# A change to a kernel

A Trainium2 kernel in Tile. Each change is traced through the code before it is run; then its result is given, and at the end why.

## The inputs

From the reference program:

~~~python
D_MODEL = 1024
BATCH = 1
SEQ = 2048
DEPTH = 1
DEC_BATCH = 1
DEC_SEQ = 64
PAST_LEN = 512
CHUNK = 64
D_A = D_MODEL
D_B = D_MODEL
D_MIX = D_A + D_B
CONV_A_W = 3
CONV_B_W = 4
SSM_HEADDIM = 64
SSM_HEADS = D_B // SSM_HEADDIM
SSM_GROUPS = 4
D_STATE = 128
D_XBC = D_B + 2 * SSM_GROUPS * D_STATE
SPLITS = [D_A, D_A, D_A, D_A, D_B, D_XBC, SSM_HEADS]
D_IN_PROJ = sum(SPLITS)
EPS = 1e-5
kernel_name = "hybrid_shortconv_ssd_stream_step"
_first_inputs = setup_inputs
_narrow_inputs = setup_inputs
~~~

The reference program's inputs, by name, type and shape:

~~~text
x_prompt: float32 [1, 2048, 1024]
x_sample: float32 [1, 64, 1024]
state_conv_a: float32 [1, 1, 2, 1024]
state_conv_b: float32 [1, 1, 3, 2048]
state_ssm: float32 [1, 1, 16, 64, 128]
c_prompt: float32 [1, 1024]
c_sample: float32 [1, 1024]
w_mod: float32 [1, 1024, 3072]
b_mod: float32 [1, 3072]
norm_in_w: float32 [1, 1024]
w_in: float32 [1, 1024, 7184]
conv_a_w: float32 [1, 3, 1024]
norm_a_w: float32 [1, 1024]
conv_b_w: float32 [1, 4, 2048]
conv_b_b: float32 [1, 2048]
dt_bias: float32 [1, 16]
a_log: float32 [1, 16]
d_skip: float32 [1, 16]
norm_b_w: float32 [1, 1024]
w_out: float32 [1, 2048, 1024]
norm_f_w: float32 [1024]
~~~

## The kernel

This version passes the check below. Parts that the changes do not touch are left out, as marked.

~~~python
from contextlib import ExitStack
import concourse.bass as bass
import concourse.tile as tile
from concourse import mybir
from concourse._compat import with_exitstack
F32 = mybir.dt.float32
F32R = mybir.dt.float32r
AF = mybir.ActivationFunctionType
ALU = mybir.AluOpType
D = 1024
NP_TOK = 2048
NS_TOK = 64
NTOK = NP_TOK + NS_TOK
KT = D // 128
NCH = 17
NH = 16
EPS = 1e-5
BLOCKS = [(0, 384, 0), (384, 384, 0), (768, 512, 0), (1280, 384, 0), (1664, 384, 64)]
# ... lines 19 to 27 left out
):
    nc = tc.nc
    PE, ACT, DVE, POOL, SP = nc.tensor, nc.scalar, nc.vector, nc.gpsimd, nc.sync
    x_prompt, x_sample = x_prompt[0], x_sample[0]
    w_mod, w_in, w_out = w_mod[0], w_in[0], w_out[0]
# ... lines 33 to 35 left out
    def pool(stack, name, bufs=1, **kw):
        return stack.enter_context(tc.tile_pool(name=name, bufs=bufs, **kw))
# ... lines 38 to 40 left out
    va_d = dram.tile([NCH, 128, 8, 128], F32, tag="va_d", name="va_d")
    r_d = dram.tile([NCH * NH, 128], F32, tag="r_d", name="r_d")
    g_d = dram.tile([2, D], F32, tag="g_d", name="g_d")
# ... lines 44 to 46 left out
    ident, umask = cst[:, 0:128], cst[:, 128:256]
# ... lines 48 to 53 left out
    cvec = const.tile([128, 2, KT], F32, tag="cvec", name="cvec")
# ... lines 55 to 59 left out
    mhalf = const.tile([128, 1], F32, tag="mhalf", name="mhalf")
    stats = pool(ctx, "stats", bufs=4)
# ... lines 62 to 71 left out
    def rsqrt_mean(ss, n, out):
        ms = stats.tile([128, 1], F32, tag="ms", name="ms")
        DVE.tensor_scalar(out=ms[:n], in0=ss, scalar1=1.0 / D, scalar2=EPS, op0=ALU.mult, op1=ALU.add)
        POOL.tensor_tensor(out=out, in0=ms[:n], in1=mhalf[:n], op=ALU.pow)
    wo = {}
    def phase_project():
# ... lines 78 to 80 left out
        hhi, hlo = [None] * KT, [None] * KT
        def open_h(name, ks):
            big = pool(hstack, name, side="right", reuse_waits="tile")
            for k in ks:
# ... lines 85 to 87 left out
        def bank(no=None):
            if no is None:
                no = ring.pop(0)
                ring.append(no)
            return psum.tile([128, 512], F32, tag=f"bank{no}", name=f"bank{no}")
        for no in range(8):
            bank(no)
        wp = pool(stack, "wp", bufs=1, reuse_waits="tile")
        wring = {"raw": [0, 1], "whi": [0, 1, 2, 3], "wlo": [0, 1, 2, 3]}
        def wtile(kind, shape, dtype, name):
            no = wring[kind].pop(0)
            wring[kind].append(no)
            return wp.tile(shape, dtype, tag=f"{kind}{no}", name=name)
        bp = pool(stack, "bp", bufs=2, reuse_waits="tile")
        def load_w(col, n=128):
            raw = wtile("raw", [128, KT, 128], F32, "raw")
            SP.dma_start(out=raw[:, :, 0:n], in_=w_in[:, col:col + n].rearrange("(k p) f -> p k f", p=128))
            return raw
        def split(raw, hi, lo):
            ACT.copy(out=hi, in_=raw)
            DVE.tensor_tensor(out=lo, in0=raw, in1=hi.bitcast(F32), op=ALU.subtract)
        def split_w(raw):
            hi = wtile("whi", [128, KT, 128], F32R, "whi")
            lo = wtile("wlo", [128, KT, 128], F32R, "wlo")
            split(raw, hi, lo)
            return hi, lo
        open_h("ha", range(4))
        start = ExitStack()
        xp = pool(start, "xp", bufs=7, reuse_waits="tile")
        mods = ExitStack()
# ... lines 118 to 124 stand in the diff
        def load_x(blk):
            b0, npr, nsm = blk
            parts = [(i * 128, 128, x_prompt[b0 + i * 128:b0 + (i + 1) * 128, :]) for i in range(npr // 128)]
            if nsm:
                parts.append((npr, nsm, x_sample))
            out = []
            for off, n, src in parts:
                t = xp.tile([128, D], F32, tag="xt", name="xt")
# ... lines 133 to 148 stand in the diff
                PE.transpose(pt[:, off:off + n], t[:n, k * 128:(k + 1) * 128], ident[:n, :n])
            return pt
        def make_h(blk, k, pt):
            b0, npr, nsm = blk
            h32 = bp.tile([128, 512], F32, tag="acc", name="h32")
            for s, o, n in ((0, 0, npr), (1, npr, nsm)):
                if n:
                    ACT.activation(out=hhi[k][:, b0 + o:b0 + o + n], in_=pt[:, o:o + n], func=AF.Identity,
                                   scale=scol[:, k, s:s + 1], bias=bcol[:, k, s:s + 1])
                    DVE.tensor_scalar(out=h32[:, o:o + n], in0=pt[:, o:o + n], scalar1=scol[:, k, s:s + 1],
                                      scalar2=bcol[:, k, s:s + 1], op0=ALU.mult, op1=ALU.add)
# ... lines 160 to 162 left out
        def load_piece(g, j):
            t = mp.tile([128, 2, 512], F32, tag="praw", name="praw", bufs=8)
            SP.dma_start(out=t, in_=w_mod.rearrange("(p k) n -> p k n", k=KT)[:, 2 * j:2 * j + 2, g * 512:(g + 1) * 512])
            return t
        def mod_native(pieces):
            ps = bank()
            for j, raw in enumerate(pieces):
                for i in range(2):
                    kk = 2 * j + i
                    PE.matmul(ps[0:2, :], cvec[:, :, kk], raw[:, i, :], start=(kk == 0), stop=(kk == KT - 1))
            return ps
        def mod_group(pieces):
            ps = bank()
            for j, raw in enumerate(pieces):
                hi = mp.tile([128, 2, 512], F32R, tag="phi", name="phi", bufs=3)
                lo = mp.tile([128, 2, 512], F32R, tag="plo", name="plo", bufs=3)
                split(raw, hi, lo)
                for i in range(2):
                    kk = 2 * j + i
                    PE.matmul(ps[0:4, :], cw[:, kk, 0:4], hi[:, i, :], start=(kk == 0), stop=False)
                    PE.matmul(ps[0:4, :], cw[:, kk, 2:6], lo[:, i, :], start=False, stop=(kk == KT - 1))
            return ps
        def mod_half(half, ps2, r):
            pm = bank()
            pm4 = pm[:, 0:8 * r].rearrange("p (a k s) -> p a k s", a=2, s=r)
            for a, ps in enumerate(ps2):
                mrow = mp.tile([4, 512], F32, tag="mrow", name="mrow")
                ACT.copy(out=mrow[0:r], in_=ps[0:r, :])
                for j in range(4):
                    PE.transpose(pm4[:, a, j, :], mrow[0:r, j * 128:(j + 1) * 128], ident[0:r, 0:r])
            m = stats.tile([128, 2, 4, 4], F32, tag="mcol", name="mcol", bufs=1)
            ks = slice(4 * half, 4 * half + 4)
            DVE.tensor_copy(out=m[:, :, :, 0:r], in_=pm4)
            if r == 4:
                DVE.tensor_tensor(out=m[:, :, :, 0:2], in0=m[:, :, :, 0:2], in1=m[:, :, :, 2:4], op=ALU.add)
            for a, col in ((0, bcol), (1, scol)):
                bm = ini[:, 64 + 8 * a + 4 * half:68 + 8 * a + 4 * half].unsqueeze(2).to_broadcast([128, 4, 2])
                DVE.tensor_tensor(out=col[:, ks, :], in0=m[:, a, :, 0:2], in1=bm, op=ALU.add)
            nin = par[:, 120 + 4 * half:124 + 4 * half].unsqueeze(2).to_broadcast([128, 4, 2])
            DVE.scalar_tensor_tensor(out=scol[:, ks, :], in0=scol[:, ks, :], scalar=1.0, in1=nin, op0=ALU.add, op1=ALU.mult)
        def project(w, blk, ps=None, ks=range(KT)):
# ... lines 204 to 206 left out
            hi, lo = w
# ... lines 208 to 217 left out
        def conv(row, wcol, taps, o, n):
            acc = bp.tile([128, 512], F32, tag="acc", name="acc")
# ... lines 220 to 224 left out
        def xbc_tile(t):
# ... lines 226 to 233 left out
            def evac(i, ps):
# ... lines 235 to 246 left out
                acc = conv(row, lambda k: cb_w(k, t), 4, b0, n)
# ... lines 248 to 298 left out
                out = bp.tile([128, 512], F32, tag="acc" if alt else "out", name="va_out", bufs=2 if alt else 3)
# ... lines 300 to 303 left out
                        DVE.tensor_copy(out=mix["va"][:, 7, 0:nsm], in_=out[:, npr:npr + nsm])
# ... lines 305 to 315 left out
        def dt_parts():
# ... lines 317 to 328 left out
            def split_dt():
                raw, w = held["raw"], held["w"]
# ... lines 331 to 343 left out
            def softplus():
# ... lines 345 to 347 left out
                pt = [bank(), bank()]
                for c in range(NCH):
                    n = 128 if c < 16 else 64
                    PE.transpose(pt[c // 12][:n, (c % 12) * 32:(c % 12) * 32 + 32], dtT[:, c * 128:c * 128 + n], ident[0:32, 0:32])
                DVE.memset(raw_t[:, 16, :], 0.0)
                for b, c0, c1, n in ((0, 0, 12, 128), (1, 12, 16, 128), (1, 16, 17, 64)):
                    v = pt[b][:, 0:384].rearrange("p (c w) -> p c w", w=32)[:n, c0 - 12 * b:c1 - 12 * b, :]
                    DVE.tensor_tensor(out=raw_t[:n, c0:c1, :], in0=v[:, :, 0:16],
                                      in1=bias[:n].unsqueeze(1).to_broadcast([n, c1 - c0, NH]), op=ALU.add)
                    DVE.tensor_tensor(out=raw_t[:n, c0:c1, :], in0=v[:, :, 16:32], in1=raw_t[:n, c0:c1, :], op=ALU.add)
# ... lines 358 to 360 left out
                DVE.tensor_scalar(out=q, in0=e, scalar1=2.0, scalar2=None, op0=ALU.add)
                DVE.reciprocal(out=q, in_=q)
                DVE.tensor_tensor(out=e, in0=e, in1=q, op=ALU.mult)
                DVE.tensor_tensor(out=q, in0=e, in1=e, op=ALU.mult)
                DVE.tensor_scalar(out=sr, in0=q, scalar1=2.0 / 15, scalar2=2.0 / 13, op0=ALU.mult, op1=ALU.add)
                for m in (11, 9, 7, 5, 3, 1):
                    DVE.tensor_tensor(out=sr, in0=sr, in1=q, op=ALU.mult)
                    DVE.tensor_scalar(out=sr, in0=sr, scalar1=2.0 / m, scalar2=None, op0=ALU.add)
                DVE.tensor_tensor(out=e, in0=e, in1=sr, op=ALU.mult)
                DVE.scalar_tensor_tensor(out=flat(dt_t), in0=flat(raw_t), scalar=0.0, in1=flat(e), op0=ALU.max, op1=ALU.add)
                DVE.tensor_scalar(out=av, in0=av, scalar1=-1.0, scalar2=None, op0=ALU.mult)
                DVE.tensor_tensor(out=raw_t, in0=dt_t, in1=av.unsqueeze(1).to_broadcast([128, NCH, NH]), op=ALU.mult)
                DVE.memset(raw_t[64:128, 16, :], 0.0)
                held["da"] = raw_t
            def decays():
                da = flat(held["da"])
                pc, pl = bank(), bank()
                PE.matmul(pc[:, 0:nn], umask, da, start=True, stop=True)
                PE.matmul(pl[:, 0:nn], ones, da, start=True, stop=True)
# ... lines 380 to 383 left out
            def turn():
                pt = bank()
                at = row_tile([128, 3, 128], "acum_t", True)
                for j, n in enumerate((128, 128, 16)):
                    PE.transpose(pt[:n, j * 128:(j + 1) * 128], flat(acum)[:, j * 128:j * 128 + n], ident)
                DVE.tensor_copy(out=at[:, 0:2, :], in_=pt[:, 0:256].rearrange("p (j t) -> p j t", t=128))
                DVE.tensor_copy(out=at[0:16, 2, :], in_=pt[0:16, 256:384])
                SP.dma_start(out=r_d[0:256, :].rearrange("(j p) t -> p j t", p=128), in_=at[:, 0:2, :])
                SP.dma_start(out=r_d[256:272, :], in_=at[0:16, 2, :])
            return load, split_dt, project_dt, softplus, decays, turn
        gate_held = {}
        def gate_load(i):
            g, j = i // 4, i % 4
# ... lines 397 to 418 stand in the diff
        def turn_state():
            it = gate_held["state"]
            ot = wtile("whi", [128, 8, 128], F32, "ssm_t")
            for hf in range(2):
                pt = bank()
                for j in range(4):
# ... lines 425 to 431 stand in the diff
        xs = load_x(BLOCKS[0])
        pieces = {0: [load_piece(0, j) for j in range(4)], 2: [load_piece(2, j) for j in range(4)]}
        o = 0
        for ap in (conv_a_w[0], norm_a_w, conv_b_w[0], conv_b_b, norm_b_w, norm_in_w):
            n = ap.shape[0] * ap.shape[1] // 128
            SP.dma_start(out=rows[o:o + n, :], in_=tile_rows(ap))
            o += n
        SP.dma_start(out=irow[0:16, :], in_=tile_rows(state_conv_a[0, 0]))
        SP.dma_start(out=irow[16:64, :], in_=tile_rows(state_conv_b[0, 0]))
        SP.dma_start(out=irow[64:80, :], in_=tile_rows(b_mod)[0:16, :])
        raws = {0: load_w(work[0][0])}
        pieces[1] = [load_piece(1, j) for j in range(4)]
        raws[1] = load_w(work[1][0])
        pieces[3] = [load_piece(3, j) for j in range(4)]
        POOL.memset(ones, 1.0)
        POOL.memset(mhalf, -0.5)
        POOL.memset(cw[:, :, 4:6].bitcast(F32), 0.0)
# ... lines 449 to 455 stand in the diff
        pt = bank()
        PE.transpose(pt[:, 0:128], rows, ident)
        PE.transpose(pt[:, 128:208], irow, ident[0:80, 0:80])
        DVE.tensor_copy(out=par, in_=pt[:, 0:128])
        DVE.tensor_copy(out=ini, in_=pt[:, 128:208])
        ws = {0: split_w(raws[0])}
# ... lines 462 to 499 stand in the diff
                if last and f == 1:
                    ws[NW] = split_w(raws.pop(NW))
        start.close()
        rpa = pool(stack, "rpa", bufs=1, reuse_waits="tile")
        rpb = pool(hstack, "rpb", bufs=2, side="right", reuse_waits="tile")
        def row_tile(shape, name, first):
# ... lines 506 to 541 stand in the diff
            order = (3, 2, 1, 0, 7, 6, 5, 4)
            for kn, k in enumerate(order):
                for (b0, npr, nsm), ps in zip(BLOCKS, pss):
                    n = npr + nsm
                    for q, (a, h) in enumerate(((hi, hhi), (hi, hlo), (lo, hhi))):
                        PE.matmul(ps[:, 0:n], a[:, k, :], h[k][:, b0:b0 + n],
                                  start=(kn == 0 and q == 0), stop=(kn == KT - 1 and q == 2))
            hstack.close()
            wop = pool(ctx, "wop", side="right", reuse_waits="tile")
            for k in reversed(range(16)):
                wo[k] = (wop.tile([128, D], F32R, tag=f"woh{k}", name=f"woh{k}"),
                         wop.tile([128, D], F32R, tag=f"wol{k}", name=f"wol{k}"))
            mix["sp1"] = pool(ctx, "sp1", side="right", reuse_waits="tile")
            raw_o = {}
            for kind in ("whi", "wlo"):
                wring[kind].pop()
            kinds = ["raw", "raw"] + ["whi", "wlo"] * 3
            def load_o(k):
                raw_o[k] = wtile(kinds[k % 8], [128, D], F32, "wo_raw")
                SP.dma_start(out=raw_o[k], in_=w_out[k * 128:(k + 1) * 128, :])
            prefetch(FIRST, 0)
            for k in range(8):
                load_o(k)
            decay(FIRST, 0)
# ... lines 566 to 577 stand in the diff
    mix = {}
    loads, held, vb_of = {}, {}, {}
    CHUNKS = [16] + list(range(16))
    FIRST = CHUNKS[0]
    def split_wo(k, raw):
        hi, lo = wo[k]
        nw = na_w(k) if k < 8 else nb_w(k - 8)
        ACT.activation(out=hi, in_=raw, func=AF.Copy, scale=nw)
        DVE.scalar_tensor_tensor(out=lo, in0=raw, scalar=nw, in1=hi.bitcast(F32), op0=ALU.mult, op1=ALU.subtract)
    def ntok(c):
        return 128 if c < 16 else 64
    def prefetch(c, hf):
        p = mix["sp1"]
        if c < 16:
            xb = p.tile([128, 8, 128], F32, tag="xb", name="xb", bufs=2)
            SP.dma_start(out=xb, in_=xb_d[c, :, hf])
            rb = p.tile([128, 8, 128], F32, tag="rb", name="rb")
            SP.dma_start(out=rb, in_=r_d[c * 16 + hf * 8:c * 16 + hf * 8 + 8, :].partition_broadcast(128))
            loads[c, hf] = [xb, rb]
            return
        xb = p.tile([128, 16, NS_TOK], F32, tag="xb", name="xb", bufs=2)
        rb = p.tile([128, 16, NS_TOK], F32, tag="rb", name="rb")
        lt = p.tile([128, 16, NS_TOK], F32, tag="lt", name="lt", bufs=2)
        SP.dma_start(out=rb, in_=r_d[256:272, 0:NS_TOK].partition_broadcast(128))
        SP.dma_start(out=xb, in_=xb_d[c, :, :, :, 0:NS_TOK].rearrange("p h s t -> p (h s) t"))
        for h in range(2):
            q = slice(8 * h, 8 * h + 8)
            loads[c, h] = [xb[:, q, :], rb[:, q, :]]
            held[c, h] = lt[:, q, :]
    def prefetch_z(c, hf):
        n = ntok(c)
        zt = mix["sp"].tile([128, 4, 128], F32, tag="zt", name="zt", bufs=2)
        SP.dma_start(out=zt[:, :, 0:n], in_=z_d[c, :, hf * 4:hf * 4 + 4, 0:n])
        loads[c, hf].append(zt)
    def decay(c, hf):
        n, h0 = ntok(c), hf * 8
        rb = loads[c, hf][1]
        if c == 16:
            lt = held[c, hf]
        else:
            lt = mix["sp1"].tile([128, 8, 128], F32, tag="lt", name="lt", bufs=2)
        for h in range(8):
            ACT.activation(out=lt[:n, h, 0:n], in_=rb[:n, h, 0:n], func=AF.Relu, scale=-1.0,
                           bias=acum[:n, c, h0 + h:h0 + h + 1])
        ACT.activation(out=lt[:n, :, 0:n], in_=lt[:n, :, 0:n], func=AF.Exp, scale=-1.0)
        held[c, hf] = lt
    def phase_mix():
        stack = ExitStack()
        psum = pool(stack, "ps2", bufs=5, space=bass.MemoryType.PSUM, reuse_waits="tile")
        sp = mix["sp"] = pool(stack, "sp", bufs=1, reuse_waits="tile")
        def bank(tag):
            return psum.tile([128, 512], F32, tag=tag, name=tag, bufs=5 if tag == "sd" else 3)
        def prefetch_va(c):
            va = sp.tile([128, 8, 128], F32, tag="va", name="va")
            SP.dma_start(out=va[:, :, 0:ntok(c)], in_=va_d[c, :, :, 0:ntok(c)])
            return va
        def prefetch_x(c):
            xr = sp.tile([128, D], F32, tag="xr", name="xr", bufs=2)
            SP.dma_start(out=xr[:ntok(c)], in_=x_prompt[c * 128:c * 128 + 128, :] if c < 16 else x_sample)
            return xr
# ... lines 638 to 646 left out
        def ssd1(c, hf):
# ... lines 648 to 673 left out
        def ssd2(c, hf):
            n = ntok(c)
            xb = loads[c, hf][0]
            lt, et, bc, xd, xe = held[c, hf]
            py, ps = bank("sd"), bank("sd")
            py4 = py.rearrange("p (s t) -> p s t", t=128)
            po4 = None
            for j in range(4):
                for e in range(2):
                    PE.matmul(py4[64 * e:64 * e + 64, j, 0:n], xd[:n, 2 * j + e, :], lt[:n, 2 * j + e, 0:n],
                              start=True, stop=True)
            if c:
                po4 = bank("sd").rearrange("p (s t) -> p s t", t=128)
                for j in range(4):
                    PE.matmul(po4[:, j, 0:n], state[:, hf, j * 128:(j + 1) * 128], xb[:, 6 + j // 2, 0:n],
                              start=True, stop=True)
            for g in range(2):
                PE.matmul(ps[:, g * 256:(g + 1) * 256], bc[:n, g, :],
                          xe[:n, 4 * g:4 * g + 4, :].rearrange("p h q -> p (h q)"), start=True, stop=True)
            held[c, hf] = et, py4, po4, ps
        def join1(c, hf):
            n = ntok(c)
            xb = loads[c, hf][0]
            et, py4, po4, ps = held[c, hf]
            yt = sp.tile([128, 4, 128], F32, tag="yt", name="yt", bufs=2)
            for j in range(4):
                DVE.scalar_tensor_tensor(out=yt[:, j, 0:n], in0=xb[:, j, 0:n], scalar=dcol[:, 4 * hf + j:4 * hf + j + 1],
                                         in1=py4[:, j, 0:n], op0=ALU.mult, op1=ALU.add)
            if c:
                DVE.tensor_tensor(out=et[:, :, 0:n], in0=po4[:, :, 0:n], in1=et[:, :, 0:n], op=ALU.mult)
                DVE.tensor_tensor(out=yt[:, :, 0:n], in0=yt[:, :, 0:n], in1=et[:, :, 0:n], op=ALU.add)
            held[c, hf] = yt, ps
        def join2(c, hf):
            n, h0 = ntok(c), hf * 8
            yt, ps = held.pop((c, hf))
            zt = loads.pop((c, hf))[2]
            if hf == 0:
                vb_of[c] = sp.tile([128, 8, 128], F32, tag="vb", name="vb")
            st = state[:, hf, :]
            if c:
                DVE.tensor_tensor(out=st.rearrange("p (h q) -> p h q", q=64), in0=st.rearrange("p (h q) -> p h q", q=64),
                                  in1=cdec[:, c, h0:h0 + 8].unsqueeze(2).to_broadcast([128, 8, 64]), op=ALU.mult)
                DVE.tensor_tensor(out=st, in0=ps, in1=st, op=ALU.add)
            else:
                DVE.tensor_copy(out=st, in_=ps)
            DVE.tensor_tensor(out=vb_of[c][:, 4 * hf:4 * hf + 4, 0:n], in0=yt[:, :, 0:n], in1=zt[:, :, 0:n], op=ALU.mult)
        def store_state(dst):
            for hf in range(2):
                ot = sp.tile([128, 4, 128], F32, tag="yt", name="ssm_out", bufs=2)
                pt = bank("sd")
                for j in range(4):
                    PE.transpose(pt[:, j * 128:(j + 1) * 128], state[:, hf, j * 128:(j + 1) * 128], ident)
                ACT.copy(out=ot, in_=pt.rearrange("p (j t) -> p j t", t=128))
                SP.dma_start(out=dst[0, 0].rearrange("(t e) q n -> (e q) t n", e=2)[:, 4 * hf:4 * hf + 4, :], in_=ot)
        def split_act(v, n, tag):
            hl = sp.tile([128, 2, 8, 128], F32R, tag=tag, name=tag)
            ACT.copy(out=hl[:, 0, :, 0:n], in_=v[:, :, 0:n])
            return hl
        def split_dve(v, n, hl, tag):
            DVE.tensor_tensor(out=hl[:, 1, :, 0:n], in0=v[:, :, 0:n], in1=hl[:, 0, :, 0:n].bitcast(F32), op=ALU.subtract)
            ACT.activation(out=v[:, :, 0:n], in_=v[:, :, 0:n], func=AF.Square)
            sq = stats.tile([128, 128], F32, tag="sq" + tag, name="sq" + tag, bufs=1)
            DVE.tensor_reduce(out=sq[:, 0:n], in_=v[:, :, 0:n].rearrange("p s t -> p t s"),
                              axis=mybir.AxisListType.X, op=ALU.add)
            return sq
        def inv_rms(sq, n, tag):
            pr = bank("sd")
            PE.matmul(pr[:n, 0:1], sq[:, 0:n], ones[:, 0:1], start=True, stop=True)
            r = stats.tile([128, 1], F32, tag=tag, name=tag, bufs=2)
            rsqrt_mean(pr[:n, 0:1], n, r[:n])
            return r
        def out_mm(hl, k0, c, nn):
            n = ntok(c)
            ps = bank("mm")
            for k in range(8):
                hi, lo = wo[k0 + k]
                for i, (a, w) in enumerate(((0, hi), (0, lo), (1, hi))):
                    PE.matmul(ps[:n], hl[:, a, k, 0:n], w[:, nn * 512:(nn + 1) * 512],
                              start=(k == 0 and i == 0), stop=(k == 7 and i == 2))
            return ps
        def take_a(c, ps, r):
            n = ntok(c)
            t = sp.tile([128, 512], F32, tag="t", name="t", bufs=2)
            ACT.activation(out=t[:n], in_=ps[:n], func=AF.Copy, scale=r[:n])
            return t
        def take_b(c, nn, t, ps, r, xr, ss):
            n, s = ntok(c), slice(nn * 512, (nn + 1) * 512)
            DVE.scalar_tensor_tensor(out=t[:n], in0=ps[:n], scalar=r[:n], in1=t[:n], op0=ALU.mult, op1=ALU.add)
            DVE.tensor_tensor(out=t[:n], in0=t[:n], in1=gate[:n, s], op=ALU.mult)
            DVE.tensor_tensor(out=xr[:n, s], in0=xr[:n, s], in1=t[:n], op=ALU.add)
            ACT.activation(out=t[:n], in_=xr[:n, s], func=AF.Square, accum_out=ss[:n, nn:nn + 1])
        def finish(c, xr, ss):
            n = ntok(c)
            DVE.tensor_tensor(out=ss[:n, 0:1], in0=ss[:n, 0:1], in1=ss[:n, 1:2], op=ALU.add)
            rf = stats.tile([128, 1], F32, tag="rf", name="rf")
            rsqrt_mean(ss[:n, 0:1], n, rf[:n])
            DVE.scalar_tensor_tensor(out=xr[:n], in0=xr[:n], scalar=rf[:n], in1=nf[:n], op0=ALU.mult, op1=ALU.mult)
            SP.dma_start(out=y_prompt[c * 128:c * 128 + 128, :] if c < 16 else y_sample, in_=xr[:n])
        state = mix["state"]
        prefetch_z(FIRST, 0)
        for e in range(2):
# ... lines 775 to 814 stand in the diff
            more = nxt is not None
            ra = inv_rms(sqa, n, "ra")
            vb = vb_of.pop(c)
            vbh = split_act(vb, n, "vbh")
            if more:
                prefetch(nxt, 1)
                prefetch_z(nxt, 1)
            if pending:
                pending[0]()
            if more:
                va = prefetch_va(nxt)
                ssd1(nxt, 0)
            sqb = split_dve(vb, n, vbh, "vbh")
            if pending:
                pending[1]()
            if ci == 1:
# ... lines 831 to 838 stand in the diff
            if more:
                ssd2(nxt, 0)
                decay(nxt, 1)
            t0 = take_a(c, pa, ra)
            if more:
                join1(nxt, 0)
                ssd1(nxt, 1)
                join2(nxt, 0)
                if nx2 is not None:
                    prefetch(nx2, 0)
                    prefetch_z(nx2, 0)
            pa = out_mm(vah, 0, c, 1)
            rb_ = inv_rms(sqb, n, "rb")
            if more:
                ssd2(nxt, 1)
            t1 = take_a(c, pa, ra)
            if more:
                vah = split_act(va, ntok(nxt), "vah")
                sqa = split_dve(va, ntok(nxt), vah, "vah")
                join1(nxt, 1)
                join2(nxt, 1)
                if nx2 is not None:
                    decay(nx2, 0)
            ss = stats.tile([128, 2], F32, tag="fs", name="fs", bufs=2)
# ... lines 863 to 873 stand in the diff
            f()
        stack.close()
    with tc.manual_schedule():
        phase_project()
        phase_mix()
_INS = ["x_prompt", "x_sample", "state_conv_a", "state_conv_b", "state_ssm", "c_prompt", "c_sample",
        "w_mod", "b_mod", "norm_in_w", "w_in", "conv_a_w", "norm_a_w", "conv_b_w", "conv_b_b",
        "dt_bias", "a_log", "d_skip", "norm_b_w", "w_out", "norm_f_w"]
_OUTS = [(1, 2048, 1024), (1, 64, 1024), (1, 1, 2, 1024), (1, 1, 3, 2048), (1, 1, 16, 64, 128),
         (1, 1, 2, 1024), (1, 1, 3, 2048), (1, 1, 16, 64, 128)]
def kernel(**inputs):
# ... lines 885 to 892 left out
    for name, a in [(n, _np.ascontiguousarray(inputs[n])) for n in _INS] + [("consts", consts)]:
        arrays[f"in_{name}_dram"] = a
        args.append(nc.dram_tensor(f"in_{name}_dram", a.shape, _mybir.dt.from_np(a.dtype), kind="ExternalInput").ap())
    for i, shape in enumerate(_OUTS):
        args.append(nc.dram_tensor(f"out_{i}_dram", shape, _mybir.dt.float32, kind="ExternalOutput").ap())
# ... lines 898 to 901 left out
~~~

## The check

Each version is built for the chip and then run in the instruction-level simulator with its race detector on. The run must end, and the outputs must be finite and agree with the reference within bounds. A version can fail by a data race, a semaphore race, a deadlock, NaN or inf, wrong values, a read of memory that it has not written, or a refusal by the build. The simulator fills memory that was never written with NaN and refuses most reads of bytes that still belong to an earlier tile. Tile gives a tile its slot at its first write; tiles of one tag take their slots in the order in which the code first writes them, while other ready work may be reordered; a deadlock over slots is found when the kernel is built.

## Change 1, to the kernel above

~~~diff
--- before.py
+++ after.py
@@ -118,7 +118,7 @@
         mp = pool(mods, "mp", bufs=2, side="right", reuse_waits="tile")
         rows = mp.tile([128, 128], F32, tag="rows", name="rows", bufs=1)
         irow = mp.tile([80, 128], F32, tag="irow", name="irow", bufs=1)
-        cw = mp.tile([128, KT, 6], F32R, tag="cw", name="cw", bufs=1)
+        cw = wp.tile([128, KT, 6], F32R, tag="cw", name="cw")
         SP.dma_start(out=cst, in_=consts)
         for s, cv in enumerate((c_prompt, c_sample)):
             SP.dma_start(out=cvec[:, s, :], in_=cv.rearrange("o (p k) -> p (o k)", k=KT))
@@ -133,16 +133,24 @@
                 SP.dma_start(out=t[:n], in_=src)
                 out.append((off, n, t))
             return out
-        def prep_x(xs):
-            for off, n, t in xs:
-                ss = stats.tile([128, 2], F32, tag="ss", name="ss")
+        def prep_sums(xs):
+            ss = stats.tile([128, 4, 2], F32, tag="ss", name="ss", bufs=2)
+            if any(n < 128 for _, n, _ in xs):
+                POOL.memset(ss, 1.0)
+            for i, (off, n, t) in enumerate(xs):
                 for h in range(2):
                     junk = bp.tile([128, 512], F32, tag="g", name="junk", bufs=1)
-                    ACT.activation(out=junk[:n], in_=t[:n, h * 512:(h + 1) * 512], func=AF.Square, accum_out=ss[:n, h:h + 1])
-                DVE.tensor_tensor(out=ss[:n, 0:1], in0=ss[:n, 0:1], in1=ss[:n, 1:2], op=ALU.add)
-                rstd = stats.tile([128, 1], F32, tag="rstd", name="rstd")
-                rsqrt_mean(ss[:n, 0:1], n, rstd[:n])
-                DVE.tensor_scalar(out=t[:n], in0=t[:n], scalar1=rstd[:n], scalar2=None, op0=ALU.mult)
+                    ACT.activation(out=junk[:n], in_=t[:n, h * 512:(h + 1) * 512], func=AF.Square,
+                                   accum_out=ss[:n, i, h:h + 1])
+            return ss
+        def prep_scale(xs, ss):
+            w = len(xs)
+            ms = stats.tile([128, 4], F32, tag="ms4", name="ms4", bufs=2)
+            DVE.tensor_tensor(out=ms[:, 0:w], in0=ss[:, 0:w, 0], in1=ss[:, 0:w, 1], op=ALU.add)
+            DVE.tensor_scalar(out=ms[:, 0:w], in0=ms[:, 0:w], scalar1=1.0 / D, scalar2=EPS, op0=ALU.mult, op1=ALU.add)
+            POOL.tensor_tensor(out=ms[:, 0:w], in0=ms[:, 0:w], in1=mhalf.to_broadcast([128, w]), op=ALU.pow)
+            for i, (off, n, t) in enumerate(xs):
+                DVE.tensor_scalar(out=t[:n], in0=t[:n], scalar1=ms[:n, i:i + 1], scalar2=None, op0=ALU.mult)
         def turn_x(xs, k, pt=None):
             pt = pt or bank()
             for off, n, t in xs:
@@ -397,22 +405,37 @@
             raw = wtile("raw", [128, 2, 512], F32, "raw_gate")
             col = 2 * D + g * 512
             SP.dma_start(out=raw, in_=w_mod.rearrange("(p k) n -> p k n", k=KT)[:, 2 * j:2 * j + 2, col:col + 512])
-            gate_held["raw"] = raw
+            gate_held[i] = raw
+        def gate_split(i):
+            hi = wtile("whi", [128, 2, 512], F32R, "ghi")
+            lo = wtile("wlo", [128, 2, 512], F32R, "glo")
+            split(gate_held.pop(i), hi, lo)
+            gate_held["w"] = hi, lo
         def gate_part(i):
-            g, j = i // 4, i % 4
-            raw = gate_held["raw"]
+            j = i % 4
+            hi, lo = gate_held["w"]
             if j == 0:
                 gate_held["no"] = ring.pop(0)
                 gate_held["ps"] = bank(gate_held["no"])
             ps = gate_held["ps"]
-            for kk in range(2):
-                PE.matmul(ps[0:2, :], cvec[:, :, 2 * j + kk], raw[:, kk, :], start=(j == 0 and kk == 0), stop=(j == 3 and kk == 1))
+            for q in range(2):
+                kk = 2 * j + q
+                PE.matmul(ps[0:4, :], cw[:, kk, 0:4], hi[:, q, :], start=(kk == 0), stop=False)
+                PE.matmul(ps[0:4, :], cw[:, kk, 2:6], lo[:, q, :], start=False, stop=(kk == KT - 1))
             if j == 3:
-                gb = bp.tile([2, 512], F32, tag="out", name="gb", bufs=3)
-                SP.dma_start(out=gb, in_=b_mod[:, 2 * D + g * 512:2 * D + (g + 1) * 512].partition_broadcast(2).rearrange("p o n -> p (o n)"))
-                DVE.tensor_tensor(out=gb, in0=ps[0:2, :], in1=gb, op=ALU.add)
-                SP.dma_start(out=g_d[:, g * 512:(g + 1) * 512], in_=gb)
+                g4 = gate_held["g4"] = bp.tile([4, 512], F32, tag="acc", name="g4")
+                DVE.tensor_copy(out=g4, in_=ps[0:4, :])
                 ring.append(gate_held["no"])
+        def gate_join(g):
+            g4 = gate_held["g4"]
+            gb = bp.tile([2, 512], F32, tag="out", name="gb", bufs=3)
+            SP.dma_start(out=gb, in_=b_mod[:, 2 * D + g * 512:2 * D + (g + 1) * 512].partition_broadcast(2).rearrange("p o n -> p (o n)"))
+            sel = stats.tile([4, 2], F32, tag="sel", name="sel", bufs=1)
+            DVE.tensor_tensor(out=sel, in0=ident[0:4, 0:2], in1=ident[0:4, 2:4], op=ALU.add)
+            pg = bank()
+            PE.matmul(pg[0:2, :], sel, g4, start=True, stop=True)
+            DVE.tensor_tensor(out=gb, in0=pg[0:2, :], in1=gb, op=ALU.add)
+            SP.dma_start(out=g_d[:, g * 512:(g + 1) * 512], in_=gb)
         def load_state():
             it = gate_held["state"] = wtile("raw", [128, 8, 128], F32, "ssm_in")
             SP.dma_start(out=it, in_=state_ssm[0, 0].rearrange("(t e) q n -> (e q) t n", e=2))
@@ -425,7 +448,7 @@
                     PE.transpose(pt[:, j * 128:(j + 1) * 128], it[:, 4 * hf + j, :], ident)
                 DVE.tensor_copy(out=ot[:, 4 * hf:4 * hf + 4, :], in_=pt.rearrange("p (j t) -> p j t", t=128))
             SP.dma_start(out=s0_d, in_=ot.rearrange("p j t -> p (j t)"))
-        NW = 4
+        NW, G0 = 4, 27
         work = [z_tile(t) for t in range(8)] + [xbc_tile(t) for t in range(16)]
         for t in range(8):
             work += a_tiles(t)
@@ -449,7 +472,7 @@
         cv = cvec.rearrange("p s k -> p k s")
         ACT.copy(out=cw[:, :, 2:4], in_=cv)
         DVE.tensor_tensor(out=cw[:, :, 0:2], in0=cv, in1=cw[:, :, 2:4].bitcast(F32), op=ALU.subtract)
-        prep_x(xs)
+        prep_scale(xs, prep_sums(xs))
         pms = [mod_native(pieces[0])]
         pts = [turn_x(xs, k, bank(k)) for k in range(4)]
         pms.append(mod_native(pieces[2]))
@@ -462,38 +485,42 @@
         mod_half(0, pms, 2)
         for k in range(4):
             make_h(BLOCKS[0], k, pts[k])
+        xs_next = load_x(BLOCKS[1])
         for i in (2, 3):
             raws[i] = load_w(work[i][0])
         half = {0: project(ws[0], BLOCKS[0], bank(0), range(4))}
         pms = [mod_group(pieces[1])]
         ws[1] = split_w(raws[1])
         half[1] = project(ws[1], BLOCKS[0], bank(1), range(4))
-        xs_next = load_x(BLOCKS[1])
         pms.append(mod_group(pieces[3]))
         for i in (2, 3):
             ws[i] = split_w(raws[i])
             half[i] = project(ws[i], BLOCKS[0], bank(i), range(4))
+        prep_scale(xs_next, prep_sums(xs_next))
         mod_half(1, pms, 4)
         mods.close()
         open_h("hb", range(4, KT))
         for k in range(4, KT):
             make_h(BLOCKS[0], k, turn_x(xs, k))
-        prep_x(xs_next)
+        xs_next2 = load_x(BLOCKS[2])
         for b in range(len(BLOCKS)):
             last = b + 1 == len(BLOCKS)
             xs = xs_next
             if b == 1:
                 ring.extend(range(4))
-            if b + 2 < len(BLOCKS):
-                xs_next = load_x(BLOCKS[b + 2])
+            xs_next = xs_next2
             for f in range(NW):
                 if not last:
                     for k in (2 * f, 2 * f + 1):
                         make_h(BLOCKS[b + 1], k, turn_x(xs, k))
                 ps = project(ws[f], BLOCKS[b], half[f], range(4, KT)) if b == 0 else project(ws[f], BLOCKS[b])
                 work[f][1](b, ps)
+                if f == 1 and b + 2 < len(BLOCKS):
+                    ss = prep_sums(xs_next)
                 if f == 2 and b + 2 < len(BLOCKS):
-                    prep_x(xs_next)
+                    prep_scale(xs_next, ss)
+                if f == 3 and b + 3 < len(BLOCKS):
+                    xs_next2 = load_x(BLOCKS[b + 3])
                 if last and f == 0:
                     raws[NW] = load_w(work[NW][0])
                     raws[NW + 1] = load_w(work[NW + 1][0])
@@ -506,36 +533,30 @@
             return (rpa if first else rpb).tile(shape, F32, tag="row", name=name)
         dt_load, dt_split, dt_project, dt_softplus, dt_decays, dt_turn = dt_parts()
         nwork = len(work)
+        hooks = {(5, -1): [dt_load], (6, 1): [dt_split], (7, -1): [dt_project], (8, 0): [dt_softplus],
+                 (9, 0): [dt_decays], (9, 3): [dt_turn], (10, -1): [load_state], (10, 2): [turn_state]}
+        for g in range(8):
+            i = G0 + g
+            hooks.setdefault((i, -1), []).append(lambda g=g: gate_load(g))
+            hooks.setdefault((i, 3), []).append(lambda g=g: gate_split(g))
+            hooks.setdefault((i + 1, 3), []).append(lambda g=g: gate_part(g))
+            if g % 4 == 3:
+                hooks.setdefault((i + 2, 0), []).append(lambda g=g: gate_join(g // 4))
+        def run(i, b):
+            for fn in hooks.get((i, b), ()):
+                fn()
         for i in range(NW, nwork):
             evac = work[i][1]
             if i + 1 < nwork:
                 ws[i + 1] = split_w(raws.pop(i + 1))
-            if i == 5:
-                dt_load()
-            if i == 6:
-                dt_split()
-            if i == 7:
-                dt_project()
-            if i == 8:
-                dt_softplus()
-            if i == 9:
-                dt_decays()
-            if i == 10:
-                dt_turn()
-            if 13 <= i < 21:
-                gate_part(i - 13)
-            if 12 <= i < 20:
-                gate_load(i - 12)
-            if i == 22:
-                load_state()
-            if i == 23:
-                turn_state()
+            run(i, -1)
             if i + 2 < nwork:
                 raws[i + 2] = load_w(work[i + 2][0])
             w = ws.pop(i)
             if i + 1 < nwork:
                 for b in range(len(BLOCKS)):
                     evac(b, project(w, BLOCKS[b]))
+                    run(i, b)
                 continue
             pss = [bank(b) for b in (5, 6, 7, 2, 3)]
             hi, lo = w
@@ -566,12 +587,12 @@
             decay(FIRST, 1)
             state = mix["state"] = mix["sp1"].tile([128, 2, 512], F32, tag="state", name="state")
             va = mix["va"] = mix["sp1"].tile([128, 8, NS_TOK], F32, tag="lt", name="va_s", bufs=2)
-            for k in range(14):
+            for k in range(12):
                 split_wo(k, raw_o.pop(k))
-                if k + 8 < 14:
+                if k + 8 < 12:
                     load_o(k + 8)
+            SP.dma_start(out=va[:, 0:7, :], in_=va_d[16, :, 0:7, 0:NS_TOK])
             SP.dma_start(out=state.rearrange("p a b -> p (a b)"), in_=s0_d)
-            SP.dma_start(out=va[:, 0:7, :], in_=va_d[16, :, 0:7, 0:NS_TOK])
             for b in (4, 0, 1, 2, 3):
                 evac(b, pss[b])
         stack.close()
@@ -775,40 +796,82 @@
             SP.dma_start(out=dcol[64 * e:64 * e + 64, :],
                          in_=d_skip.rearrange("o (j e) -> o e j", e=2)[0, e].partition_broadcast(64))
         prefetch_z(FIRST, 1)
-        va = mix["va"]
-        ssd1(FIRST, 0)
-        ssd2(FIRST, 0)
-        join1(FIRST, 0)
-        ssd1(FIRST, 1)
-        nxt = CHUNKS[1]
+        def late_wo(ks):
+            for k in ks:
+                raw = sp.tile([128, D], F32, tag="xr", name="wo_raw", bufs=2)
+                SP.dma_start(out=raw, in_=w_out[k * 128:(k + 1) * 128, :])
+                raw_o[k] = raw
+        raw_o = {}
+        late_wo((12, 13))
+        va, f, nxt, nx2 = mix["va"], FIRST, CHUNKS[1], CHUNKS[2]
+        n = ntok(f)
+        vah = split_act(va, n, "vah")
+        ssd1(f, 0)
+        sqa = split_dve(va, n, vah, "vah")
+        pa = out_mm(vah, 0, f, 0)
+        ra = inv_rms(sqa, n, "ra")
+        ssd2(f, 0)
+        t0 = take_a(f, pa, ra)
+        join1(f, 0)
+        ssd1(f, 1)
+        join2(f, 0)
         prefetch(nxt, 0)
         prefetch_z(nxt, 0)
-        vah = split_act(va, ntok(FIRST), "vah")
-        sqa = split_dve(va, ntok(FIRST), vah, "vah")
-        join2(FIRST, 0)
-        ssd2(FIRST, 1)
+        for k in (12, 13):
+            split_wo(k, raw_o[k])
+        late_wo((14, 15))
+        pa = out_mm(vah, 0, f, 1)
+        ssd2(f, 1)
+        t1 = take_a(f, pa, ra)
+        join1(f, 1)
+        join2(f, 1)
+        vb = vb_of.pop(f)
+        vbh = split_act(vb, n, "vbh")
+        sqb = split_dve(vb, n, vbh, "vbh")
+        decay(nxt, 0)
+        prefetch(nxt, 1)
+        prefetch_z(nxt, 1)
+        for k in (14, 15):
+            split_wo(k, raw_o[k])
+        va = prefetch_va(nxt)
+        xr = prefetch_x(f)
+        gate = sp.tile([128, D], F32, tag="gate", name="gate")
+        nf = sp.tile([128, D], F32, tag="nf", name="nf")
+        SP.dma_start(out=gate, in_=g_d[1].partition_broadcast(128))
+        SP.dma_start(out=nf, in_=norm_f_w.partition_broadcast(128))
+        store_state(ssm_s)
+        ssd1(nxt, 0)
+        rb_ = inv_rms(sqb, n, "rb")
+        pb0 = out_mm(vbh, 8, f, 0)
+        ss = stats.tile([128, 2], F32, tag="fs", name="fs", bufs=2)
+        ssd2(nxt, 0)
+        decay(nxt, 1)
+        vah = split_act(va, ntok(nxt), "vah")
+        join1(nxt, 0)
+        ssd1(nxt, 1)
+        join2(nxt, 0)
+        take_b(f, 0, t0, pb0, rb_, xr, ss)
+        sqa = split_dve(va, ntok(nxt), vah, "vah")
+        prefetch(nx2, 0)
+        prefetch_z(nx2, 0)
+        pb1 = out_mm(vbh, 8, f, 1)
+        ssd2(nxt, 1)
+        join1(nxt, 1)
+        join2(nxt, 1)
+        decay(nx2, 0)
         pt = bank("sd")
         PE.transpose(pt[:, 0:128], stash, ident)
-        tail = sp.tile([128, 128], F32, tag="t", name="tail", bufs=2)
-        DVE.tensor_copy(out=tail, in_=pt[:, 0:128])
+        tail = sp.tile([128, 128], F32, tag="yt", name="tail", bufs=2)
+        ACT.copy(out=tail, in_=pt[:, 0:128])
         SP.dma_start(out=tile_rows(conv_b_p[0, 0]), in_=tail[0:48, :])
         SP.dma_start(out=tile_rows(conv_b_s[0, 0]), in_=tail[48:96, :])
         SP.dma_start(out=tile_rows(conv_a_p[0, 0]), in_=tail[96:112, :])
         SP.dma_start(out=tile_rows(conv_a_s[0, 0]), in_=tail[112:128, :])
-        for k in (14, 15):
-            raw = sp.tile([128, D], F32, tag="xr", name="wo_raw", bufs=2)
-            SP.dma_start(out=raw, in_=w_out[k * 128:(k + 1) * 128, :])
-            split_wo(k, raw)
-        decay(nxt, 0)
-        xr = prefetch_x(FIRST)
-        gate = sp.tile([128, D], F32, tag="gate", name="gate")
-        nf = sp.tile([128, D], F32, tag="nf", name="nf")
-        SP.dma_start(out=gate, in_=g_d[1].partition_broadcast(128))
-        SP.dma_start(out=nf, in_=norm_f_w.partition_broadcast(128))
-        join1(FIRST, 1)
-        join2(FIRST, 1)
-        pending = None
-        for ci, c in enumerate(CHUNKS):
+        def ends(c, t, ps, r, xr, ss):
+            return (lambda: take_b(c, 1, t, ps, r, xr, ss)), (lambda: finish(c, xr, ss))
+        pending = ends(f, t1, pb1, rb_, xr, ss)
+        xr = prefetch_x(nxt)
+        for ci, c in list(enumerate(CHUNKS))[1:]:
             n = ntok(c)
             nxt = CHUNKS[ci + 1] if ci + 1 < NCH else None
             nx2 = CHUNKS[ci + 2] if ci + 2 < NCH else None
@@ -831,8 +894,6 @@
                 SP.dma_start(out=gate, in_=g_d[0].partition_broadcast(128))
             if more:
                 xr_next = prefetch_x(nxt)
-            if ci == 0:
-                store_state(ssm_s)
             if ci == NCH - 1:
                 store_state(ssm_p)
             pa = out_mm(vah, 0, c, 0)
@@ -863,11 +924,7 @@
             pb0 = out_mm(vbh, 8, c, 0)
             take_b(c, 0, t0, pb0, rb_, xr, ss)
             pb1 = out_mm(vbh, 8, c, 1)
-            def end1(c=c, t=t1, ps=pb1, r=rb_, xr=xr, ss=ss):
-                take_b(c, 1, t, ps, r, xr, ss)
-            def end2(c=c, xr=xr, ss=ss):
-                finish(c, xr, ss)
-            pending = (end1, end2)
+            pending = ends(c, t1, pb1, rb_, xr, ss)
             if more:
                 xr = xr_next
         for f in pending:
~~~

### Trace

1. The hunks in order.
 - `cw` moves from `mp` to `wp` (192 B per partition).
 - `prep_x` becomes `prep_sums` and `prep_scale`, with tags `ss` [128,4,2] and `ms4`, both bufs=2.
 - The gate is split into hi and lo: `gate_held[i]`, `gate_split`, `gate_part`, `gate_join`; tags `raw`, `whi`, `wlo`, `acc`, `out`, `sel`; one ring bank.
 - `G0 = 27` is added. `load_x` calls move, with `xs_next2` (tag `xt`, 7 slots).
 - A `hooks` table runs dt, state and gate steps at (tile, block).
 - `split_wo` in the project phase stops at k = 12, and two DMAs swap.
 - The first chunk of `phase_mix` is peeled; tags `xr`, `t`, `yt`, `lt`, `xb`, `rb`, `zt`, `va`, `vb`, `vah`, `vbh`, and banks `sd` (5) and `mm` (3).
 - `store_state(ssm_s)` leaves the loop, and `ends` builds `pending`.

2. `cw` life. Its columns 4:6 get the POOL memset, 2:4 the `ACT.copy`, 0:2 the DVE subtract, all before `mod_group`. `mods.close()` no longer frees it, so `gate_part` at tile 28 reads live bytes. The move closes.

3. `prep_sums`. Blocks 0, 1 and 3 have w=3 full parts, block 2 has w=4, and block 4 has three full parts plus n=64. `prep_scale` reads `ss[:, 0:w, :]` on all 128 rows. Are rows 64 to 127 of part 3 written? `if any(n < 128 ...): POOL.memset(ss, 1.0)` writes them before the accumulators, as a tracked overlap. The pow sees (1+1)/1024+EPS there, which is finite. `mhalf` is memset on 128 rows beforehand. POOL reads SBUF only.

4. `xt` slots. Block 0 takes 0-2, block 1 takes 3-5, block 2 takes 6,0,1,2. Block 0's last read, `turn_x(xs, k)` for k=4..7, precedes that load. At b=0, f=3, block 3 takes 3,4,5 after block 1's k=6,7 transposes. At b=1, f=3, block 4 takes 6,0,1,2 after block 2's last transposes. Block 4 is summed and scaled at b=2 and turned at b=3. At b=3 `xs_next = xs_next2` is harmless. Blocks and data match.

5. Gate arithmetic. Rows 0:2 of the bank get c_lo·w_hi + c_hi·w_lo, rows 2:4 get c_hi·w_hi + 0·w_lo. `start` is true only at kk=0 and its output covers the same rows as the rest, so the group is whole; the bank is out of `ring` from j=0 to j=3. `sel[p,m]` is 1 at p=m and p=m+2, so the small matmul adds the two halves. `g4` is copied PSUM to SBUF by DVE; `gb` reads one PSUM input and one SBUF input. All of this is legal.

6. Gate order. At key (28,3) the list is part(0), split(1), because g=0 is appended first. So `gate_held["w"]` is still piece 0 when read. The same holds at (31,3), with part(3) then split(4).

7. Ring `raw`, two slots, tile 27: split of 28 frees A, `gate_load(0)` takes B, `load_w(29)` takes A. (27,3) reads B. Tile 28: split frees A, `gate_load(1)` takes B, `load_w(30)` takes A. At tile 35 no gate load comes, and `load_w(37)` takes B, already read.
 Ring `whi`: w28 in s, ghi0 in s+1, w29 in s+2, ghi1 in s+3, w30 in s after tile 28's projections. ghi2 takes s+1 after part(0). Each reuse follows the old tile's last read.

8. `g4` sits in `acc`, bufs=2, written at (31,3) and read at (32,0). Evacuations (31,4) and (32,0) come between. Could two `acc` tiles be taken there? If both were live at once, that would make the second wait on `g4`, whose reader comes later: a cycle. The `a_tiles` bodies are left out. The printed `"acc" if alt else "out"` shows that the final product need not use `acc`. No printed line gives two; it stays a risk. The second pair, (35,3) to (36,0), has the same form.

9. Moved dt and state hooks. `load_state` takes a raw slot at (10,-1), `load_w(12)` takes the other, and `turn_state` at (10,2) reads before `load_w(13)`. `s0_d` is written far before its read.
 `dt_split` now follows `load_w(8)`. If the dt weight is in the `raw` ring, that load waits for a split needing only already loaded data. Stores of two evacuations may queue behind it, and no printed line shows either one needing such a store to proceed.
 `dt_softplus` at (8,0) and `dt_turn` at (9,3) now fall inside an xbc tile. `acum_t` uses `rpa`, bufs=1. Whether an xbc row or `dtT` is in `rpa` is left out; a second open slot risk.

10. End of project. `wring[kind].pop()` removes the latest slot, which belongs to the last weight, since no gate split follows tile 35. Loads 8..11 reuse slots after `split_wo(0..3)`. The swapped DMAs write different tiles.
 Space: only `cw` grows a project pool, by 192 B, while `stats` changes by a few dozen bytes; the total cannot be formed with const pools left out.

11. Peeled chunk, `sp1` tags.
 `lt`: FIRST in 0, `va_s` in 1; `decay(nxt,0)` takes 1 after `split_dve(va)`; `decay(nxt,1)` takes 0 after `ssd2(f,1)`; `decay(nx2,0)` takes 1 after `ssd2(nxt,0)`.
 `xb`: nxt,0 in 1; nxt,1 in 0 after `join1(f,1)`; nx2,0 in 1 after `join1(nxt,0)`.
 `rb`, one slot: each prefetch follows the previous half's `decay`. In the printed loop too, `prefetch(nxt,1)` precedes `ssd1(nxt,0)`.
 `zt`: each third tile follows the matching `join2`.

12. `xr`: 12 in 0, 13 in 1, 14 and 15 after `split_wo` of 12 and 13, `xr(f)` after 14, `xr(nxt)` after 15. The loop's next one follows `pending[1]`. All of `wo[8..15]` is written before `out_mm(vbh, 8, f, 0)`, and `wo[0..7]` before the first `out_mm`.
 `vb`, `vah`, `vbh` and `sqvah`/`sqvbh` are each last read before the next write. `yt`: two joins, two state stores, two joins, then `tail`; each slot is free by then.

13. PSUM. `mm`: pa, pa, pb0, pb1 in 0,1,2,0; the loop's first takes 1, read by `take_a`. Slot 0's pb1 is read by `pending[0]` before the loop reaches it again. `sd`: `ssd2`, `join1`, `ssd1`, `join2` run in the loop's own order, so `ps` is held across the same calls; `inv_rms` and the stores finish their bank at once.

14. State and gate values. `store_state(ssm_s)` follows `join2(f,1)` and precedes `join2(nxt,0)`, which overwrites with a copy at c=0. `gate` holds `g_d[1]` through `take_b(f,1)` in `pending[0]`; the write of `g_d[0]` at `ci == 1` comes after. `prefetch_va(nxt)`, `xr` and `vb_of[nxt]` all exist before the loop starts at ci=1, and `ends` binds its arguments by call, so no late binding occurs.

15. Weighing. No certain fault was found. The riskiest visible access is `g4` in the two-slot `acc` ring; its write and read enclose only evacuations (31,4) and (32,0), and no printed line takes two `acc` tiles there. Next is `acum_t` or `dtT` against an xbc row. Either could be a slot deadlock at build. The forecast is a pass, with deadlock as the alternative.

Verdict before the run: it passes the check (chance of passing: 68 in 100).

### Result

The version passed the check.

## Why change 1 passed

A near version deadlocked:

~~~text
DeadlockException: Deadlock detected!
Tile raw_gate_6338 (needed by I-6339, InstDMACopy from kernel.py::407) is waiting for a slot of tag 'raw1' of pool 'wp' (bufs=1); all of that tag's slots are held by raw_gate_6178.
If the tiles on a line above must be live at the same time, raise bufs= for their tag or give some of them another tag.
  line 955, in kernel: with _tile.TileContext(nc) as tc:
~~~

From that version to this one:

~~~diff
--- before.py
+++ after.py
@@ -539,5 +539,5 @@
             i = G0 + g
             hooks.setdefault((i, -1), []).append(lambda g=g: gate_load(g))
-            hooks.setdefault((i + 1, 0), []).append(lambda g=g: gate_split(g))
+            hooks.setdefault((i, 3), []).append(lambda g=g: gate_split(g))
             hooks.setdefault((i + 1, 3), []).append(lambda g=g: gate_part(g))
             if g % 4 == 3:
~~~

The risk is the `raw` ring, where `wring` gives two tags of one slot each. At tile 27 `gate_load(0)` takes the slot left free by weight 27, and `load_w(29)` takes the one weight 28 has just left. At tile 28 `gate_load(1)` comes back to the first slot. It is free in written order only if `gate_split(0)` has already been written. The line `hooks.setdefault((i, 3), [])` with `gate_split(g)` puts that split at (27,3), ahead of the load at (28,-1).

The near version keyed the split to `(i + 1, 0)`, that is (28,0), after the load. Its message says that a `raw_gate` tile needed by a DMA waits for `raw1`, held by another `raw_gate`. The pair is likely pieces 0 and 1, or a later neighbouring pair. The message names no blocking chain. Likely, written order keeps the releasing split behind the waiting load.

The kernel before the change ran `gate_part(i - 13)`, the reader, before `gate_load(i - 12)`. The deciding rule, that a new tile of a full tag waits while an old one holds the slot, comes from the message; that the old tile holds it until its last reader is done is the reading that fits the one moved line. The near fault was found at build, so no program reached a chip.

The trace in hindsight. The forecast was right. Step 7 decided it: it walked tiles 27, 28 and 35 and placed the split at (27,3) before the next load into B. Recounted, its slots agree, and so do the list order in step 6 and the `xt`, `yt` and `mm` turns. Step 15 ranked `g4` in `acc` as riskiest, although the near run broke in the `raw` ring. Steps 8 and 9 rested on left-out bodies: `a_tiles`, the dt parts and the users of `rpa`. The pass settles the `acc` and `rpa` doubts and the dt weight's slot for this build.

To carry over. When a change moves the read of a staged tile in a one-slot-per-tag ring, check that the read is still written before the next load that comes round to the same slot, or that neither the read nor anything written ahead of it on its engine waits for something behind that load, over the first trips and the last.
